# A change to a kernel

A Trainium2 kernel in raw Bass for eight cores. Each change is traced through the code before it is run; then its result is given, and at the end why.

## The reference

~~~python
import jax, jax.numpy as jnp
from jax import lax
import numpy as np
D_MODEL = 1024
BATCH = 8
SEQ = 2048
DEPTH = 4
DEC_BATCH = 8
DEC_SEQ = 64
PAST_LEN = 1024
CHUNK = 64
D_MIX = D_MODEL
D_POOL = D_MIX // 2
D_CONV = D_MIX - D_POOL
POOL_WINDOWS = (2, 4, 8, 16)
N_POOL_GROUPS = len(POOL_WINDOWS)
POOL_GROUP = D_POOL // N_POOL_GROUPS
POOL_STATE = max(POOL_WINDOWS) - 1
N_CONV_HEADS = 8
CONV_HEAD = D_CONV // N_CONV_HEADS
CONV_WIDTH = 3
D_FF = ((8 * D_MODEL // 3 + 127) // 128) * 128
D_IN = D_POOL + 3 * D_CONV
EPS = 1e-6
kernel_name = "hybrid_pool_shortconv_streaming_encoder_step"
def rmsnorm(x, g):
    xf = x.astype(jnp.float32)
    y = xf * lax.rsqrt(jnp.mean(xf * xf, axis=-1, keepdims=True) + EPS)
    return (y * g.astype(jnp.float32)).astype(x.dtype)
def head_rmsnorm(x, n_heads, g):
    b, t, c = x.shape
    xf = x.astype(jnp.float32).reshape(b, t, n_heads, c // n_heads)
    y = xf * lax.rsqrt(jnp.mean(xf * xf, axis=-1, keepdims=True) + EPS)
    return (y.reshape(b, t, c) * g.astype(jnp.float32)).astype(x.dtype)
def causal_dwconv(x, buf, w):
    t = x.shape[1]
    xp = jnp.concatenate([buf.astype(x.dtype), x], axis=1)
    y = sum(w[k] * xp[:, k:k + t] for k in range(CONV_WIDTH))
    return y, xp[:, -(CONV_WIDTH - 1):]
def multiscale_pool(v, buf, offset):
    b, t, c = v.shape
    L = POOL_STATE
    xp = jnp.concatenate([buf.astype(v.dtype), v], axis=1)
    cs = jnp.cumsum(xp.astype(jnp.float32), axis=1)
    cs0 = jnp.concatenate([jnp.zeros((b, 1, c), jnp.float32), cs], axis=1)
    pos = offset + jnp.arange(t)
    means = []
    for gi, w in enumerate(POOL_WINDOWS):
        sl = slice(gi * POOL_GROUP, (gi + 1) * POOL_GROUP)
        s = cs0[:, L + 1:L + 1 + t, sl] - cs0[:, L + 1 - w:L + 1 - w + t, sl]
        cnt = jnp.minimum(pos + 1, w).astype(jnp.float32)[None, :, None]
        means.append(s / cnt)
    mean = jnp.concatenate(means, axis=-1)
    out = (mean - v.astype(jnp.float32)).astype(v.dtype)
    return out, xp[:, -L:]
def layer(x, pool_buf, conv_buf, ffn_buf, offset, w_in, pool_mix, pool_scale, conv_w,
          g_pool_out, g_conv_out, w_out, g_pre_mix, g_post_mix, g_pre_ffn, g_post_ffn,
          w_up, ffn_conv_w, w_down):
    b, t, _ = x.shape
    h = rmsnorm(x, g_pre_mix)
    z = h @ w_in
    v = z[..., :D_POOL]
    gb = z[..., D_POOL:D_POOL + D_CONV]
    gc = z[..., D_POOL + D_CONV:D_POOL + 2 * D_CONV]
    u = z[..., D_POOL + 2 * D_CONV:]
    pooled, new_pool = multiscale_pool(v, pool_buf, offset)
    ya = jnp.einsum('btgc,gcd->btgd', pooled.reshape(b, t, N_POOL_GROUPS, POOL_GROUP),
                    pool_mix).reshape(b, t, D_POOL) * pool_scale
    conv_out, new_conv = causal_dwconv(gc * u, conv_buf, conv_w)
    yb = gb * conv_out
    mix = jnp.concatenate([head_rmsnorm(ya, N_POOL_GROUPS, g_pool_out),
                           head_rmsnorm(yb, N_CONV_HEADS, g_conv_out)], axis=-1) @ w_out
    x = x + rmsnorm(mix, g_post_mix)
    h = rmsnorm(x, g_pre_ffn)
    up, new_ffn = causal_dwconv(h @ w_up, ffn_buf, ffn_conv_w)
    f = (jax.nn.silu(up[..., :D_FF]) * up[..., D_FF:]) @ w_down
    x = x + rmsnorm(f, g_post_ffn)
    return x, new_pool, new_conv, new_ffn
def setup_inputs(seed: int = 0) -> dict:
    key = jax.random.key(seed)
    ks = jax.random.split(key, 24)
    f32 = jnp.float32
    def nrm(k, shape, scale):
        return jax.random.normal(k, shape, f32) * scale
    def gain(k, shape):
        return 1.0 + 0.02 * jax.random.normal(k, shape, f32)
    return {
        "x_prompt": nrm(ks[0], (BATCH, SEQ, D_MODEL), 1.0),
        "x_sample": nrm(ks[1], (DEC_BATCH, DEC_SEQ, D_MODEL), 1.0),
        "state_pool": nrm(ks[2], (DEPTH, DEC_BATCH, POOL_STATE, D_POOL), 1.0),
        "state_conv": nrm(ks[3], (DEPTH, DEC_BATCH, CONV_WIDTH - 1, D_CONV), 1.0),
        "state_ffn_conv": nrm(ks[4], (DEPTH, DEC_BATCH, CONV_WIDTH - 1, 2 * D_FF), 1.0),
        "w_in": nrm(ks[5], (DEPTH, D_MODEL, D_IN), D_MODEL ** -0.5),
        "pool_mix": nrm(ks[6], (DEPTH, N_POOL_GROUPS, POOL_GROUP, POOL_GROUP), POOL_GROUP ** -0.5),
        "pool_scale": gain(ks[7], (DEPTH, D_POOL)),
        "conv_w": nrm(ks[8], (DEPTH, CONV_WIDTH, D_CONV), CONV_WIDTH ** -0.5),
        "g_pool_out": gain(ks[9], (DEPTH, D_POOL)),
        "g_conv_out": gain(ks[10], (DEPTH, D_CONV)),
        "w_out": nrm(ks[11], (DEPTH, D_MIX, D_MODEL), D_MIX ** -0.5),
        "g_pre_mix": gain(ks[12], (DEPTH, D_MODEL)),
        "g_post_mix": gain(ks[13], (DEPTH, D_MODEL)),
        "g_pre_ffn": gain(ks[14], (DEPTH, D_MODEL)),
        "g_post_ffn": gain(ks[15], (DEPTH, D_MODEL)),
        "w_up": nrm(ks[16], (DEPTH, D_MODEL, 2 * D_FF), D_MODEL ** -0.5),
        "ffn_conv_w": nrm(ks[17], (DEPTH, CONV_WIDTH, 2 * D_FF), CONV_WIDTH ** -0.5),
        "w_down": nrm(ks[18], (DEPTH, D_FF, D_MODEL), D_FF ** -0.5),
        "g_final": gain(ks[19], (D_MODEL,)),
    }
def reference(x_prompt, x_sample, state_pool, state_conv, state_ffn_conv, w_in, pool_mix,
              pool_scale, conv_w, g_pool_out, g_conv_out, w_out, g_pre_mix, g_post_mix,
              g_pre_ffn, g_post_ffn, w_up, ffn_conv_w, w_down, g_final):
    bp = x_prompt.shape[0]
    dt = x_prompt.dtype
    xp, xs = x_prompt, x_sample
    pool_p, conv_p, ffn_p, pool_s, conv_s, ffn_s = [], [], [], [], [], []
    for l in range(DEPTH):
        weights = (w_in[l], pool_mix[l], pool_scale[l], conv_w[l], g_pool_out[l], g_conv_out[l],
                   w_out[l], g_pre_mix[l], g_post_mix[l], g_pre_ffn[l], g_post_ffn[l],
                   w_up[l], ffn_conv_w[l], w_down[l])
        xp, a, c, f = layer(xp,
                            jnp.zeros((bp, POOL_STATE, D_POOL), dt),
                            jnp.zeros((bp, CONV_WIDTH - 1, D_CONV), dt),
                            jnp.zeros((bp, CONV_WIDTH - 1, 2 * D_FF), dt),
                            0, *weights)
        pool_p.append(a); conv_p.append(c); ffn_p.append(f)
        xs, a, c, f = layer(xs, state_pool[l], state_conv[l], state_ffn_conv[l],
                            PAST_LEN, *weights)
        pool_s.append(a); conv_s.append(c); ffn_s.append(f)
    y_prompt = rmsnorm(xp, g_final)
    y_sample = rmsnorm(xs, g_final)
    return (y_prompt, y_sample,
            jnp.stack(pool_p), jnp.stack(conv_p), jnp.stack(ffn_p),
            jnp.stack(pool_s), jnp.stack(conv_s), jnp.stack(ffn_s))
~~~

## The kernel

This version passes the check below. Parts that the changes do not touch are left out, as marked.

~~~python
import numpy as np
from contextlib import ExitStack
import concourse.bass as bass
import concourse.mybir as mybir
from concourse.bass_utils import run_bass_kernel_spmd
F32 = mybir.dt.float32
BF16 = mybir.dt.bfloat16
ALU = mybir.AluOpType
AF = mybir.ActivationFunctionType
PE, ACT, DVE, POOL, SP = "pe", "act", "dve", "pool", "sp"
COMPUTE = (PE, ACT, DVE, POOL)
ENGINES = (PE, ACT, DVE, POOL, SP)
NCORES = 8
L = 4
D = 1024
KT = 8
DFF = 2816
NPAIR = 22
SEQ = 2048
DSEQ = 64
EPS = 1e-6
UNIT = 2048
# ... lines 23 to 28 stand in the diff
PBANK = 512
H0 = 32
NB0 = 1152
PR1 = 896
S1 = 912
NB1 = 976
class Buf:
    def __init__(self, name, t, width, psum=False):
        self.name = name
        self.t = t
        self.width = width
        self.recs = []
        self.psum = psum
# ... lines 42 to 45 left out
        self.eng = eng
# ... lines 47 to 49 left out
        self.kind = kind
        self.cost = cost
        self.group = group
        self.after = after
# ... lines 54 to 61 left out
class Item:
    __slots__ = ("eng", "ops", "cost", "prio", "succ", "need", "ready", "kind", "idx")
    def __init__(self, eng, kind, prio):
        self.eng = eng
        self.ops = []
        self.cost = 0.0
        self.prio = prio
        self.succ = []
        self.need = 0
        self.ready = 0.0
        self.kind = kind
        self.idx = 0
# ... lines 74 to 79 stand in the diff
        self.group = None
        self.ngroup = 0
    def begin(self):
        self.ngroup += 1
        self.group = self.ngroup
    def end(self):
        self.group = None
    def op(self, eng, fn, reads=(), writes=(), dma=False, cost=0.1, kind=None, after=()):
# ... lines 88 to 95 left out
        wr = [(b,) + span(b, lo, hi) for (b, lo, hi) in writes]
        for (b, lo, hi) in rd:
# ... lines 98 to 100 left out
        for (b, lo, hi) in wr:
# ... lines 102 to 104 left out
        for (b, lo, hi) in wr:
            b.recs = [r for r in b.recs if not (lo <= r[0] and r[1] <= hi)]
            b.recs.append((lo, hi, "w", o))
        for (b, lo, hi) in rd:
# ... lines 109 to 112 left out
    def schedule(self):
# ... lines 114 to 125 left out
        for it in items:
            pre = {}
            for o in it.ops:
                for d in o.deps:
                    pre[of[d.seq].idx] = True
                for d in o.after:
                    pre[of[d.seq].idx] = True
            pre.pop(it.idx, None)
            it.need = len(pre)
            for k in pre:
                items[k].succ.append(it)
# ... lines 137 to 143 stand in the diff
        cand = {}
# ... lines 145 to 152 stand in the diff
                    if it.kind == "w" and len(recent) >= 2:
                        s = max(s, recent[-2] - 1.5)
                    c = it.cost
                    if e == ACT and it.kind in ("silu", "root") and it.kind != table:
                        c += 1.4
                    if best is None or s + (0.02 if e == PE else 0.5 * c) < b_start:
                        best, b_start = it, s
# ... lines 160 to 162 left out
            it, s = cand[e]
            queue[e].remove(it)
            streams[e] += it.ops
            left -= 1
            stale.add(e)
            if it.ops[0].is_dma:
# ... lines 169 to 189 stand in the diff
                if e == ACT and it.kind in ("silu", "root"):
                    if it.kind != table:
                        c += 1.4
                    table = it.kind
                free[e] = s + c
                done = s + c
                lat = self.LAT[e]
# ... lines 197 to 203 stand in the diff
    def resolve(self):
        hist = {e: [] for e in (ACT, POOL, SP)}
        for e in ENGINES:
            for k, o in enumerate(self.streams[e]):
                o.pos = k
# ... lines 209 to 216 left out
        for e in ENGINES:
            for o in self.streams[e]:
                last = {}
                for d in o.deps:
                    if d.is_dma:
                        o.waits.append(d)
# ... lines 223 to 226 left out
                for d in last.values():
                    assert d.eng != e or d.pos < o.pos
                    d.signal = True
                    o.waits.append(d)
                if o.dma_prev is not None:
                    o.waits.append(o.dma_prev)
# ... lines 233 to 238 left out
    def emit(self, sems):
        tl = sems["tl"]
        dsem = sems["dma"]
        def run_stream(e, h):
            waited = {}
            for o in self.streams[e]:
                need = {}
                for d in o.waits:
                    if d.is_dma:
                        key = ("dma", d.eng, d.dma_sem)
                        val = d.dma_val
                        sem = dsem[d.eng][d.dma_sem]
                    else:
                        key = ("tl", d.eng)
                        val = d.count
                        sem = tl[d.eng]
# ... lines 255 to 263 left out
                if o.is_dma:
                    ins.then_inc(dsem[o.eng][o.dma_sem], 16)
                elif o.signal:
                    ins.then_inc(tl[o.eng], 1)
# ... lines 268 to 274 left out
class V:
    def __init__(self, b, off, n, dt, p=128):
        self.b = b
        self.off = off
        self.n = n
        self.dt = dt
        self.p = p
        if dt == F32:
            assert off + n <= b.width, (b.name, off, n, b.width)
            self.base = b.t[0:p, off:off + n]
        else:
            assert n % 2 == 0 and off + n // 2 <= b.width, (b.name, off, n, b.width)
            self.base = b.t[0:p, off:off + n // 2].bitcast(BF16)
    def ap(self, lo, hi):
        assert 0 <= lo < hi <= self.n, (self.b.name, lo, hi, self.n)
        return self.base[:, lo:hi]
    def r(self, lo, hi):
        assert 0 <= lo < hi <= self.n, (self.b.name, lo, hi, self.n)
        if self.dt == F32:
            return (self.b, self.off + lo, self.off + hi)
        return (self.b, self.off + lo // 2, self.off + (hi + 1) // 2)
    def rows(self, p):
        return self if p == self.p else V(self.b, self.off, self.n, self.dt, p)
def _fm(vec):
    return np.ascontiguousarray(vec.reshape(-1, 128).T)
def _unit(w, cols):
    k = w.shape[0] // 128
    u = w[:, cols].reshape(k, 128, len(cols)).transpose(1, 0, 2)
# ... lines 303 to 309 stand in the diff
    tab += [("d", i) for i in range(NPAIR // 2)]
    return tab
def pack_weights(w_in, w_out, w_up, w_down):
    tab = unit_table()
    out = np.empty((L, len(tab), 128, UNIT), np.float32)
    r = lambda base, j: np.arange(base + 128 * j, base + 128 * j + 128)
    for l in range(L):
        for q, (kind, i) in enumerate(tab):
# ... lines 318 to 339 left out
def build_nc():
    nc = bass.Bass("TRN2", target_bir_lowering=False)
    tab = unit_table()
    NU = len(tab)
    xp_d = nc.dram_tensor("xp", [SEQ, D], F32, kind="ExternalInput").ap()
    xs_d = nc.dram_tensor("xs", [DSEQ, D], F32, kind="ExternalInput").ap()
    stp_d = nc.dram_tensor("stp", [128, L * 4 * 15], F32, kind="ExternalInput").ap()
    stc_d = nc.dram_tensor("stc", [128, L * 4 * 2], F32, kind="ExternalInput").ap()
    stf_d = nc.dram_tensor("stf", [128, L * 44 * 4], F32, kind="ExternalInput").ap()
    vec_d = nc.dram_tensor("vecs", [128, NV], F32, kind="ExternalInput").ap()
    gain_d = nc.dram_tensor("gains", [L * 4 + 1, D], F32, kind="ExternalInput").ap()
    wts_d = nc.dram_tensor("wts", [L, NU, 128, UNIT], F32, kind="ExternalInput").ap()
    pm_d = nc.dram_tensor("pm", [L, 128, 512], F32, kind="ExternalInput").ap()
    yp_d = nc.dram_tensor("yp", [SEQ, D], F32, kind="ExternalOutput").ap()
    ys_d = nc.dram_tensor("ys", [DSEQ, D], F32, kind="ExternalOutput").ap()
# ... lines 355 to 357 left out
    G_PREM, G_POSTM, G_PREF, G_POSTF, G_FIN = 0, 1, 2, 3, 4 * L
    HW = H0 + NB0
    es = ExitStack()
    with es:
        def sbuf(name, n32):
            t = es.enter_context(nc.sbuf_tensor("sb_" + name, [128, n32], F32))
            return Buf(name, t, n32)
# ... lines 365 to 369 left out
        b_vec = sbuf("vec", NV)
        b_stp = sbuf("stp", L * 4 * 15)
        b_stc = sbuf("stc", L * 4 * 2)
        b_cv = sbuf("cv", L * 4 * 15)
        b_cc = sbuf("cc", L * 4 * 2)
# ... lines 375 to 380 stand in the diff
        R_N = 4 * NB0 + NPAIR * NB0 // 2
        b_r = sbuf("r", R_N)
        pst = es.enter_context(nc.psum_tensor("psum_all", [128, 8 * PBANK], F32))
        b_ps = Buf("ps", pst, 8 * PBANK, psum=True)
        sems = {"tl": {e: es.enter_context(nc.semaphore("tl_" + e)) for e in COMPUTE},
                "dma": {e: [es.enter_context(nc.semaphore("d_%s_%d" % (e, i))) for i in range(8)]
                        for e in (ACT, POOL, SP)}}
        P = Prog()
        xv = [V(b_x, i * D, D, F32) for i in range(9)]
        hv = [V(b_h, kt * HW // 2, HW, BF16) for kt in range(KT)]
        h3 = b_h.t[:, :].bitcast(BF16).rearrange("p (k c) -> p k c", k=KT)
        wslot = [V(b_w, s * UNIT // 2, UNIT, BF16) for s in range(NSLOT)]
        gv = {"post": V(b_g, 0, D, F32), "pre": V(b_g, D, D, F32), "tmp": V(b_tp, D, D, F32)}
        vec = V(b_vec, 0, NV, F32)
# ... lines 395 to 401 stand in the diff
        tmp = [V(b_tp, i * D, D, F32) for i in range(2)]
        junk = [V(b_tp, i * D, D, BF16) for i in range(2)]
        hst = [V(b_hs, i * 512, D, BF16) for i in range(2)]
        o = 0
        def take(n, cnt, dt=F32):
            nonlocal o
            w = n if dt == F32 else n // 2
            vs = [V(b_r, o + i * w, n, dt) for i in range(cnt)]
# ... lines 410 to 424 left out
        cat = [V(b_r, cat_off + kt * NB0 // 2, NB0, BF16) for kt in range(KT)]
        o = 0
        fa = take(NB0, 4)
        actv = take(NB0, NPAIR, BF16)
        assert o <= R_N, o
        def vcol(l, off):
            c = l * NV_L + off
# ... lines 432 to 445 stand in the diff
        def act_op(out_ap, out_rs, in_ap, in_rs, func, n, psum, scale=None, bias=None, accum=None, kind=None):
            kw = {}
            reads, writes = list(in_rs), list(out_rs)
            if scale is not None:
                if isinstance(scale, tuple):
                    kw["scale"] = scale[0]
                    reads.append(scale[1])
                else:
                    kw["scale"] = scale
            if bias is not None:
                kw["bias"] = bias[0]
                reads.append(bias[1])
            if accum is not None:
                kw["accum_out"] = accum[0]
                writes.append(accum[1])
            after = ()
            if kind is not None:
                after = order["root" if kind == "silu" else "silu"][-1:]
            ob = P.op(ACT, lambda h: h.activation(out=out_ap, in_=in_ap, func=func, **kw), reads=reads, writes=writes,
                      cost=t_act(n, psum, bias is not None or isinstance(scale, tuple)) + (0.19 if accum else 0.0),
                      kind=kind, after=after)
            if kind is not None:
                order[kind].append(ob)
        def act(out, in_, func, **kw):
            (ov, olo, ohi), (iv, ilo, ihi) = out, in_
            act_op(ov.ap(olo, ohi), [ov.r(olo, ohi)], iv.ap(ilo, ihi), [iv.r(ilo, ihi)], func, ihi - ilo, iv.b.psum, **kw)
        def tt(eng, out, in0, in1, op):
            (ov, olo, ohi), (av, alo, ahi), (bv, blo, bhi) = out, in0, in1
            oa, aa, ba = ov.ap(olo, ohi), av.ap(alo, ahi), bv.ap(blo, bhi)
            P.op(eng, lambda h: h.tensor_tensor(oa, aa, ba, op),
                 reads=[av.r(alo, ahi), bv.r(blo, bhi)], writes=[ov.r(olo, ohi)],
                 cost=t_dve(ohi - olo) if eng == DVE else t_pool(ohi - olo))
        def stt_op(oa, ors, aa, ars, scalar, ba, brs, op0, op1, n):
            reads = list(ars) + list(brs)
            if isinstance(scalar, tuple):
                sc = scalar[0]
                reads.append(scalar[1])
# ... lines 483 to 489 stand in the diff
                   bv.ap(blo, bhi), [bv.r(blo, bhi)], op0, op1, ohi - olo)
        def ts(out, in0, scalar, op):
            (ov, olo, ohi), (av, alo, ahi) = out, in0
            oa, aa = ov.ap(olo, ohi), av.ap(alo, ahi)
            sc, sr = scalar
            P.op(DVE, lambda h: h.tensor_scalar(oa, aa, sc, None, op), reads=[av.r(alo, ahi), sr],
                 writes=[ov.r(olo, ohi)], cost=0.12 + 0.0006 * (ohi - olo))
        def copy(eng, out_ap, out_r, in_ap, in_r):
            if eng == ACT:
                act_op(out_ap, [out_r], in_ap, [in_r], AF.Copy, 4, True)
            else:
                P.op(eng, lambda h: h.tensor_copy(out_ap, in_ap), reads=[in_r], writes=[out_r],
                     cost=0.3 if eng == POOL else 0.09)
        def vcopy(eng, out, in_):
            (ov, olo, ohi), (iv, ilo, ihi) = out, in_
            copy(eng, ov.ap(olo, ohi), ov.r(olo, ohi), iv.ap(ilo, ihi), iv.r(ilo, ihi))
        def memset(eng, out, val):
# ... lines 507 to 515 stand in the diff
                ring[0] += 1
            s = ring[0]
            ring[0] += n
            return [(s + i) % 8 for i in range(n)]
        memset(DVE, (ones128, 0, 128), 1.0 / 128)
        memset(DVE, (onesblk, 0, 128), 0.0)
        oa = onesblk.base[0:64, 0:64]
        P.op(DVE, lambda h: h.memset(oa, 1.0 / 64), writes=[onesblk.r(0, 128)])
# ... lines 524 to 541 stand in the diff
                done_upto = min(wstate["live"]) if wstate["live"] else wstate["used"]
                if q - NSLOT >= done_upto or (limit is not None and limit <= 0):
# ... lines 544 to 550 stand in the diff
        def next_unit(kind):
            q = wstate["used"]
            wstate["used"] += 1
            (_, ui) = wseq[q]
            assert tab[ui][0] == kind, (tab[ui], kind)
            wstate["live"].add(q)
            if wstate["issued"] <= q:
                issue_weights()
            assert wstate["issued"] > q
            return wslot[q % NSLOT], q
        def release(q):
            wstate["live"].discard(q)
            issue_weights()
        ss_ctr = [0]
        def ss_col(p):
            c = ss_ctr[0] % 32
# ... lines 567 to 606 stand in the diff
        def tiles_of(bi):
            ts_ = []
# ... lines 609 to 658 stand in the diff
                def z_mm(c, bank, j, ui, half):
                    ws = zu[j][ui][0]
                    a, n = H0 + c["a"], c["n"]
                    P.begin()
                    for kt in range(KT):
# ... lines 664 to 668 left out
                def z_part(j, ci, i):
# ... lines 670 to 697 left out
                    for k in range(j + 1):
# ... lines 699 to 701 left out
                        else:
                            ext = w - 2 * sh
                            dst = Tk[k]
                            tt(POOL, (dst, 16 - ext, 16 + n), (cur, off - ext, off + n),
                               (cur, off - ext - sh, off + n - sh), ALU.add)
# ... lines 707 to 712 stand in the diff
                    bu = zbank(0)
                    z_mm(c, bu, j, 1, 0)
                    tt(DVE, (cu, 2, 2 + n), (bu, 0, n), (gc, 0, n), ALU.mult)
# ... lines 716 to 729 stand in the diff
                        e = 2 + (n if bi == 0 else PR1 - a)
                        copy(POOL, b_cc.t[:, o2:o2 + 2], (b_cc, o2, o2 + 2), cu.ap(e - 2, e), cu.r(e - 2, e))
                        if samp:
                            e = 16 + n
                            copy(POOL, b_stp.t[:, o15:o15 + 15], (b_stp, o15, o15 + 15), v.ap(e - 15, e),
                                 v.r(e - 15, e))
# ... lines 736 to 776 stand in the diff
                            a, p = t["a"], t["p"]
                            P.begin()
                            for kt in (2 * ui, 2 * ui + 1):
                                for hf in range(2):
                                    c0_ = (kt % 2) * D + hf * 512
                                    mm((banks[2 * pk + hf], 0, 512), (lhs[kt], a, a + p), (ws, c0_, c0_ + 512),
                                       kt == 0, kt == nk - 1)
                            P.end()
# ... lines 785 to 795 stand in the diff
                    P.op(DVE, lambda h, o_=hc_ap, i_=hs_ap: h.tensor_copy(o_, i_),
                         reads=[hv[kt].r(H0 + NB0 - 2, H0 + NB0) for kt in range(KT)],
                         writes=[(b_hc, l * KT, l * KT + KT)])
                else:
                    hc_ap = b_hc.t[:, l * KT:l * KT + KT].bitcast(BF16).rearrange("p (k c) -> p k c", c=2)
                    hd_ap = h3[:, :, H0 - 2:H0]
                    P.op(DVE, lambda h, o_=hd_ap, i_=hc_ap: h.tensor_copy(o_, i_),
# ... lines 803 to 809 stand in the diff
                    for kt in range(KT):
                        mm((bank, lo, lo + n), (ws, kt * 256 + t_ * 128, kt * 256 + t_ * 128 + 128),
                           (hv[kt], H0 + a, H0 + a + n), kt == 0, kt == KT - 1)
                    P.end()
                def conv(dst, pieces, jt, state, tail):
# ... lines 815 to 867 left out
                def u_full(i, ws):
                    fs = []
                    for t_ in range(2):
# ... lines 871 to 886 left out
                        else:
                            ks = take_banks(2, True)
                            base = ks[0] * PBANK
                            u_mm(ws, t_, banks[ks[0]], 0, -2, 512)
                            u_mm(ws, t_, banks[ks[1]], 0, 510, NB1 - 510)
# ... lines 892 to 905 stand in the diff
                if last_layer and bi == 1:
                    dma(SP, offn_d, b_uo.t[:, :], reads=[(b_uo, 0, b_uo.width)])
                    for (bp_, bs_, dd) in ((b_cv, b_stp, opool_d), (b_cc, b_stc, oconv_d)):
                        for s, bb in enumerate((bp_, bs_)):
                            dma(SP, dd[s], bb.t[:, :], reads=[(bb, 0, bb.width)])
                boundary = last_layer and bi == 0
                if boundary:
                    load_gain("tmp", G_PREM)
                du = [next_unit("d") for _ in range(NPAIR // 2)]
                waiting = []
                groups = [[t] for t in tiles[:-NLAST]] + [tiles[-NLAST:]]
# ... lines 917 to 934 stand in the diff
        P.resolve()
        run = P.emit(sems)
        with nc.Block() as block:
            @block.sync
            def _(h):
                run(SP, h)
            @block.scalar
            def _(h):
# ... lines 943 to 997 left out
~~~

## The check

Each version is built for the chip and then run in the instruction-level simulator with its race detector on. The run must end, and the outputs must be finite and agree with the reference within bounds. A version can fail by a data race, a semaphore race, a deadlock, NaN or inf, wrong values, a read of memory that it has not written, or a refusal by the build. The simulator fills memory that was never written with NaN and refuses most reads of bytes that still belong to an earlier tile.

## Change 1, to the kernel above

~~~diff
--- before.py
+++ after.py
@@ -23,6 +23,8 @@
 NSLOT = 14
 NLEAD = 3
 NLAST = 2
+EARLY = (0, 2)
+ZORDER = (3, 2, 1, 0)
 V_PSCALE, V_GPOOL, V_GCONV, V_CW, V_FW = 0, 4, 8, 12, 24
 NV_L = 156
 NV = L * NV_L
@@ -74,6 +76,7 @@
 class Prog:
     DMA_RING = 8
     LOOK = {PE: 24, ACT: 48, DVE: 48, POOL: 40, SP: 24}
+    PE_SLACK = 1.0
     LAT = {PE: 0.25, ACT: 0.12, DVE: 0.10, POOL: 0.12, SP: 0.0}
     def __init__(self):
         self.ops = []
@@ -137,7 +140,7 @@
         queue = {e: [it for it in items if it.eng == e] for e in ENGINES}
         free = {e: 0.0 for e in ENGINES}
         table = "none"
-        link = {"w": 0.0, "t": 0.0, "d": 0.0}
+        link = 0.0
         streams = {e: [] for e in ENGINES}
         recent = []
         left = len(items)
@@ -145,8 +148,12 @@
         stale = set(ENGINES)
         while left:
             for e in stale:
-                best, b_start = None, 0.0
+                best, b_start, held = None, 0.0, False
                 for it in queue[e][:self.LOOK[e]]:
+                    if it.kind == "f":
+                        if held:
+                            continue
+                        held = True
                     if it.need:
                         continue
                     s = max(free[e], it.ready)
@@ -169,21 +176,16 @@
                 free[e] = s + (0.62 if e == POOL else 0.15)
                 k = it.kind
                 if k == "w":
-                    b = max(s + 1.6, link["w"])
-                    link["w"] = b + 3.2
-                    done = b + 4.2
+                    link = max(s + 1.6, link) + 3.1
+                    done = link + 1.3
                     recent.append(done)
                     stale.add(POOL)
                 elif k == "t":
-                    b = max(s + 1.0, link["t"])
-                    dur = 2.6 if link["w"] > b else 1.5
-                    link["t"] = b + dur
-                    done = b + dur + 0.9
+                    link = max(s + 0.8, link) + 1.5
+                    done = link + 0.8
                 else:
-                    b = max(s + 1.4, link["d"])
-                    dur = it.cost * (1.7 if link["w"] > b else 1.0)
-                    link["d"] = b + dur
-                    done = b + dur + 1.2
+                    link = max(s + 1.4, link) + it.cost
+                    done = link + 1.2
                 lat = 0.08
             else:
                 c = it.cost + (0.0 if e == PE else 0.04)
@@ -197,7 +199,8 @@
             for t in it.succ:
                 t.need -= 1
                 own = t.eng == e and not it.ops[0].is_dma
-                t.ready = max(t.ready, done + ((0.0 if e == PE else 0.06) if own else lat))
+                slack = self.PE_SLACK if t.eng == PE and t.kind == "mix" and not own else 0.0
+                t.ready = max(t.ready, done + slack + ((0.0 if e == PE else 0.06) if own else lat))
                 if t.need == 0:
                     stale.add(t.eng)
         self.streams = streams
@@ -303,7 +306,7 @@
     return u.reshape(128, k * len(cols))
 def unit_table():
     tab = []
-    for j in range(4):
+    for j in ZORDER:
         tab += [("z", 2 * j), ("z", 2 * j + 1)]
     tab += [("o", i) for i in range(4)]
     tab += [("u", i) for i in range(NPAIR)]
@@ -375,6 +378,7 @@
         b_uo = sbuf("uo", L * 44 * 4)
         b_hc = sbuf("hc", L * KT)
         b_cst = sbuf("cst", 128 + 1 + 64 + 3)
+        b_id = sbuf("id", 64)
         b_ss = sbuf("ss", 32)
         b_tp = sbuf("tp", 2 * D)
         b_hs = sbuf("hs", 2 * 512)
@@ -395,7 +399,9 @@
         pmbuf = V(b_pm, 0, 512, BF16)
         ones128 = V(b_cst, 0, 128, BF16)
         onesblk = V(b_cst, 64, 128, BF16)
+        ident = V(b_id, 0, 128, BF16)
         epsv = V(b_cst, 128, 1, F32)
+        halfv = V(b_cst, 193, 1, F32)
         invc = [V(b_cst, 129 + 16 * g, 16, F32) for g in range(4)]
         banks = [V(b_ps, k * PBANK, PBANK, F32) for k in range(8)]
         bankpair = [V(b_ps, k * 2 * PBANK, 2 * PBANK, F32) for k in range(4)]
@@ -432,14 +438,15 @@
             return vec.ap(c, c + 1), vec.r(c, c + 1)
         def t_act(n, psum, ptr):
             return (0.165 if psum else 0.205) + 0.00084 * n + (0.1 if ptr else 0.0)
-        def t_dve(n):
-            return 0.08 + 0.05 * (n > 64) + 0.00113 * n
+        def t_dve(n, near=False):
+            return 0.15 if n <= 64 else (0.17 + 0.00163 * n if near else 0.17 + 0.00109 * n)
         def t_pool(n):
             return 0.2 if n <= 32 else 0.1 + 0.0023 * n
+        mixing = [False]
         def mm(out, lhsT, rhs, start, stop):
             (ov, olo, ohi), (lv, llo, lhi), (rv, rlo, rhi) = out, lhsT, rhs
             oa, la, ra = ov.rows(lhi - llo).ap(olo, ohi), lv.ap(llo, lhi), rv.ap(rlo, rhi)
-            P.op(PE, lambda h: h.matmul(oa, la, ra, start=start, stop=stop),
+            P.op(PE, lambda h: h.matmul(oa, la, ra, start=start, stop=stop), kind="mix" if mixing[0] else None,
                  reads=[lv.r(llo, lhi), rv.r(rlo, rhi)], writes=[ov.r(olo, ohi)],
                  cost=max(0.07, ((ohi - olo) / 2.4 + 2.5) / 1000))
         order = {"silu": [], "root": []}
@@ -483,7 +490,7 @@
             else:
                 sc = scalar
             P.op(DVE, lambda h: h.scalar_tensor_tensor(oa, aa, sc, ba, op0, op1), reads=reads, writes=list(ors),
-                 cost=t_dve(n))
+                 cost=t_dve(n, n <= 512 and not ars[0][0].psum))
         def stt(out, in0, scalar, in1, op0, op1):
             (ov, olo, ohi), (av, alo, ahi), (bv, blo, bhi) = out, in0, in1
             stt_op(ov.ap(olo, ohi), [ov.r(olo, ohi)], av.ap(alo, ahi), [av.r(alo, ahi)], scalar,
@@ -507,9 +514,9 @@
             (ov, olo, ohi) = out
             oa = ov.ap(olo, ohi)
             P.op(eng, lambda h: h.memset(oa, val), writes=[ov.r(olo, ohi)], cost=0.12)
-        def dma(eng, out_ap, in_ap, reads=(), writes=(), cost=2.0, kind="d"):
+        def dma(eng, out_ap, in_ap, reads=(), writes=(), cost=2.0, kind="d", after=()):
             P.op(eng, lambda h: h.dma_start(out=out_ap, in_=in_ap), reads=list(reads), writes=list(writes), dma=True,
-                 cost=cost, kind=kind)
+                 cost=cost, kind=kind, after=after)
         ring = [0]
         def take_banks(n, even=False):
             if even and ring[0] % 2:
@@ -524,18 +531,26 @@
         ob = onesblk.base[64:128, 64:128]
         P.op(DVE, lambda h: h.memset(ob, 1.0 / 64), writes=[onesblk.r(0, 128)])
         memset(DVE, (epsv, 0, 1), EPS)
+        memset(DVE, (halfv, 0, 1), -0.5)
         for g in range(4):
             w = 2 << g
             memset(DVE, (invc[g], 0, 16), 1.0)
             for t in range(min(w - 1, 16)):
                 memset(DVE, (invc[g], t, t + 1), float(w) / (t + 1))
+        memset(DVE, (ident, 0, 128), 1.0)
+        ida = ident.ap(0, 128)
+        P.op(POOL, lambda h: h.affine_select(ida, ida, [[1, 128]], ALU.is_equal, 0.0, base=0, channel_multiplier=-1),
+             reads=[ident.r(0, 128)], writes=[ident.r(0, 128)], cost=0.6)
         hz = h3[:, :, H0 - 2:H0]
         P.op(DVE, lambda h: h.memset(hz, 0.0), writes=[hv[kt].r(H0 - 2, H0) for kt in range(KT)])
-        def load_gain(slot, row):
+        def load_gain(slot, row, kind="d"):
             g = gv[slot]
-            dma(SP, g.ap(0, D), gain_d[row:row + 1, :].broadcast_to([128, D]), writes=[g.r(0, D)], cost=2.0)
+            dma(SP, g.ap(0, D), gain_d[row:row + 1, :].broadcast_to([128, D]), writes=[g.r(0, D)], cost=1.8,
+                kind=kind, after=turned)
         wseq = [(l, ui) for blk in range(2) for l in range(L) for ui in range(NU)]
         wstate = {"issued": 0, "used": 0, "live": set()}
+        turned = []
+        wgate = {}
         def issue_weights(limit=None):
             while wstate["issued"] < len(wseq):
                 q = wstate["issued"]
@@ -544,7 +559,7 @@
                     break
                 (l, ui) = wseq[q]
                 sv = wslot[q % NSLOT]
-                dma(POOL, sv.ap(0, UNIT), wts_d[l, ui], writes=[sv.r(0, UNIT)], kind="w")
+                dma(POOL, sv.ap(0, UNIT), wts_d[l, ui], reads=wgate.pop(q, ()), writes=[sv.r(0, UNIT)], kind="w" if q >= NSLOT else "f", cost=3.1, after=turned)
                 wstate["issued"] += 1
                 if limit is not None:
                     limit -= 1
@@ -567,40 +582,68 @@
             ss_ctr[0] += 1
             v = V(b_ss, c, 1, F32, p)
             return v.ap(0, 1), v.r(0, 1), v
-        def rstd_tok(src, p, jk):
+        def rstd_tok(src, p, used, eng=ACT):
             a1, r1, v1 = ss_col(p)
-            act((jk.rows(p), 0, D), src, AF.Square, accum=(a1, r1))
+            (sv, slo, shi) = src
+            if isinstance(used, V):
+                oj, rj, sj = used.rows(p).ap(0, D), [used.r(0, D)], sv.ap(slo, shi)
+            else:
+                (vs, lo) = used
+                w0, st = vs[0].off, vs[1].off - vs[0].off
+                oj = vs[0].b.t[0:p, w0:w0 + 8 * st].bitcast(BF16).rearrange("p (k c) -> p k c", k=8)[:, :, lo:lo + 128]
+                rj = [v.r(lo, lo + 128) for v in vs[:8]]
+                sj = sv.ap(slo, shi).rearrange("p (k c) -> p k c", k=8)
+            act_op(oj, rj, sj, [sv.r(slo, shi)], AF.Square, D, sv.b.psum, scale=1.0 / 32, accum=(a1, r1))
             a2, r2, v2 = ss_col(p)
+            if eng == POOL:
+                tt(POOL, (v2, 0, 1), (v1, 0, 1), (epsv.rows(p), 0, 1), ALU.add)
+                tt(POOL, (v2, 0, 1), (v2, 0, 1), (halfv.rows(p), 0, 1), ALU.pow)
+                return (a2, r2)
             ev = epsv.rows(p)
-            act((v2, 0, 1), (v1, 0, 1), AF.Ln, scale=1.0 / D, bias=(ev.ap(0, 1), ev.r(0, 1)), kind="root")
+            act((v2, 0, 1), (v1, 0, 1), AF.Ln, bias=(ev.ap(0, 1), ev.r(0, 1)), kind="root")
             act((v2, 0, 1), (v2, 0, 1), AF.Exp, scale=-0.5, kind="root")
             return (a2, r2)
         hst_ctr = [0]
-        def pre_tile(t, gslot):
+        def pre_tile(t, gslot, used, eng=ACT, pair=None):
             p = t["p"]
             x = xv[t["x"]].rows(p)
-            rs = rstd_tok((x, 0, D), p, junk[t["k"]])
-            hb = hst[hst_ctr[0] % 2].rows(p)
+            k = hst_ctr[0] % 2
             hst_ctr[0] += 1
+            hb = hst[k].rows(p)
+            rs = rstd_tok((x, 0, D), p, used, eng)
             stt((hb, 0, D), (x, 0, D), rs, (gv[gslot].rows(p), 0, D), ALU.mult, ALU.mult)
             a = H0 + t["a"]
-            src, dst = hb.ap(0, D), h3[:, :, a:a + p]
-            P.op(SP, lambda h: h.dma_start_transpose(out=dst, in_=src), reads=[hb.r(0, D)],
-                 writes=[hv[kt].r(a, a + p) for kt in range(KT)], dma=True, kind="t")
-        def final_tile(t, gslot, dst):
+            dst, wr = h3[:, :, a:a + p], [hv[kt].r(a, a + p) for kt in range(KT)]
+            if pair is not None:
+                mixing[0] = True
+                P.begin()
+                for kt in range(KT):
+                    mm((pair[kt // 4], kt % 4 * 128, kt % 4 * 128 + p), (hb, kt * 128, kt * 128 + 128), (ident.rows(p), 0, p),
+                       True, True)
+                P.end()
+                mixing[0] = False
+                o = pair[0].off
+                src = pst[:, o:o + 2 * PBANK].rearrange("p (k c) -> p k c", k=KT)[:, :, 0:p]
+                act_op(dst, wr, src, [(b_ps, o, o + 2 * PBANK)], AF.Copy, KT * p, True)
+                return
+            src = hb.ap(0, D)
+            turned.append(P.op(SP, lambda h: h.dma_start_transpose(out=dst, in_=src), reads=[hb.r(0, D)],
+                               writes=wr, dma=True, kind="t"))
+            del turned[:-1]
+        def final_tile(t, gslot, dst, used):
             p = t["p"]
             x = xv[t["x"]].rows(p)
-            rs = rstd_tok((x, 0, D), p, junk[t["k"]])
+            rs = rstd_tok((x, 0, D), p, used)
             stt((x, 0, D), (x, 0, D), rs, (gv[gslot].rows(p), 0, D), ALU.mult, ALU.mult)
             dma(SP, dst, x.ap(0, D), reads=[x.r(0, D)], cost=1.5)
         tmp_ctr = [0]
-        def post_tile(t, pk, add_eng, ntmp=2):
+        def post_tile(t, pk, used, add_eng, ntmp=2):
             p = t["p"]
             f = bankpair[pk].rows(p)
-            t["k"] = tmp_ctr[0] % ntmp
+            k = tmp_ctr[0] % ntmp
             tmp_ctr[0] += 1
-            rs = rstd_tok((f, 0, D), p, junk[t["k"]])
-            tv = tmp[t["k"]].rows(p)
+            rs = rstd_tok((f, 0, D), p, used)
+            tv = tmp[k].rows(p)
             stt((tv, 0, D), (f, 0, D), rs, (gv["post"].rows(p), 0, D), ALU.mult, ALU.mult)
             x = xv[t["x"]].rows(p)
             tt(add_eng, (x, 0, D), (x, 0, D), (tv, 0, D), ALU.add)
@@ -609,50 +652,60 @@
             n, t0 = (NB0, 0) if bi == 0 else (PR1, NB0)
             for i in range(n // 128):
                 a = t0 + 128 * i
-                ts_.append(dict(x=i, a=128 * i, p=128, k=i % 2, src=xp_d[a:a + 128, :], dst=yp_d[a:a + 128, :]))
+                ts_.append(dict(x=i, a=128 * i, p=128, src=xp_d[a:a + 128, :], dst=yp_d[a:a + 128, :]))
             if bi == 1:
-                ts_.append(dict(x=7, a=S1, p=64, k=0, src=xs_d[:, :], dst=ys_d[:, :]))
+                ts_.append(dict(x=7, a=S1, p=64, src=xs_d[:, :], dst=ys_d[:, :]))
             return ts_
-        def load_x(t):
+        def load_x(t, gate=(), kind="f"):
             x = xv[t["x"]].rows(t["p"])
-            dma(SP, x.ap(0, D), t["src"], writes=[x.r(0, D)], cost=1.6)
+            dma(SP, x.ap(0, D), t["src"], reads=gate, writes=[x.r(0, D)], cost=1.6, kind=kind)
         btiles = [tiles_of(0), tiles_of(1)]
-        load_x(btiles[0][0])
-        load_gain("pre", G_PREM)
+        first = btiles[0]
+        def xr(i):
+            return xv[i].r(0, 1)
+        def sr(i):
+            return wslot[i].r(0, 2)
+        load_x(first[0])
+        load_gain("pre", G_PREM, "f")
+        load_x(first[1])
+        load_x(first[2])
+        wgate.update({0: (xr(first[1]["x"]),), 4: (xr(first[4]["x"]),), 6: (xr(first[7]["x"]),)})
         issue_weights(2)
-        for t in btiles[0][1:3]:
+        dma(POOL, pmbuf.ap(0, 512), pm_d[0], writes=[pmbuf.r(0, 512)], cost=0.8, kind="f")
+        issue_weights(2)
+        dma(SP, vec.ap(0, NV), vec_d, writes=[vec.r(0, NV)], cost=1.0, kind="f")
+        load_x(first[3], (sr(2),))
+        for t in first[4:6]:
             load_x(t)
-        dma(POOL, pmbuf.ap(0, 512), pm_d[0], writes=[pmbuf.r(0, 512)], cost=0.8)
-        dma(SP, vec.ap(0, NV), vec_d, writes=[vec.r(0, NV)], cost=1.0)
+        issue_weights(2)
+        load_x(first[6], (sr(4),))
+        for t in first[7:]:
+            load_x(t)
+        for bb, dd in ((b_stp, stp_d), (b_stc, stc_d), (b_uo, stf_d)):
+            dma(SP, bb.t[:, :], dd, writes=[(bb, 0, bb.width)], cost=1.0, kind="f")
         v3 = b_vec.t[:, :].rearrange("p (l c) -> p l c", l=L)
         sg, sp_ = v3[:, :, V_GPOOL:V_GPOOL + 4], v3[:, :, V_PSCALE:V_PSCALE + 4]
-        for t in btiles[0][:3]:
-            pre_tile(t, "pre")
+        for i, t in enumerate(first[:3]):
+            pre_tile(t, "pre", junk[i % 2], ACT, [banks[2 * i], banks[2 * i + 1]])
         P.op(DVE, lambda h: h.tensor_tensor(sg, sg, sp_, ALU.mult), reads=[vec.r(0, NV)], writes=[vec.r(0, NV)])
-        late_pre = []
-        def first_loads():
-            issue_weights()
-            for t in btiles[0][3:]:
-                load_x(t)
-            for bb, dd in ((b_stp, stp_d), (b_stc, stc_d), (b_uo, stf_d)):
-                dma(SP, bb.t[:, :], dd, writes=[(bb, 0, bb.width)], cost=1.0)
-        late_pre += [(t, "pre") for t in btiles[0][3:]]
+        late_pre = [(t, "pre", True) for t in first[3:]]
         CH = [[dict(a=0, n=384), dict(a=384, n=384), dict(a=768, n=384)],
               [dict(a=0, n=512), dict(a=512, n=464)]]
-        started = False
         for bi in range(2):
             tiles = btiles[bi]
             chunks = CH[bi]
             nb = NB0 if bi == 0 else NB1
             for l in range(L):
                 last_layer = l == L - 1
-                zu = [[next_unit("z"), next_unit("z")] for j in range(4)]
+                zu = {j: [next_unit("z"), next_unit("z")] for j in ZORDER}
+                ou = [next_unit("o") for _ in range(4)]
                 if ring[0] % 2:
                     ring[0] += 1
                 zr = [(ring[0] + i) % 8 for i in range(8)]
                 zc = [0, 0, 0]
-                def zbank(kind, zr=zr, zc=zc):
-                    base, n = ((0, 4), (4, 2), (6, 2))[kind]
+                zlay = [((0, 4), (4, 2), (6, 2))]
+                def zbank(kind, zr=zr, zc=zc, zlay=zlay):
+                    base, n = zlay[0][kind]
                     k = zr[base + zc[kind] % n]
                     zc[kind] += 1
                     return banks[k]
@@ -707,6 +760,7 @@
                             cur, off = dst, 16
                     if bi == 0 and ci == 0:
                         tt(POOL, (tf, 0, 16), (tf, 0, 16), (invc[j], 0, 16), ALU.mult)
+                    stt((po, 0, n), (tf, 0, n), 1.0 / w, (v, 16, 16 + n), ALU.mult, ALU.subtract)
                     bg = zbank(0)
                     z_mm(c, bg, j, 0, 1)
                     act((gc, 0, n), (bg, 0, n), AF.Copy)
@@ -716,14 +770,13 @@
                     if samp:
                         q = 2 + S1 - 2 - a
                         copy(DVE, cu.ap(q, q + 2), cu.r(q, q + 2), b_stc.t[:, o2:o2 + 2], (b_stc, o2, o2 + 2))
-                    ts((cav, 0, n), (cu, 2, 2 + n), vcol(l, V_CW + 8 + j), ALU.mult)
+                    act((cav, 0, n), (cu, 2, 2 + n), AF.Copy, scale=vcol(l, V_CW + 8 + j))
                     bb = zbank(0)
                     z_mm(c, bb, j, 1, 1)
                     for k, sh in ((1, 1), (0, 2)):
                         stt((cav, 0, n), (cu, 2 - sh, 2 - sh + n), vcol(l, V_CW + 4 * k + j), (cav, 0, n),
                             ALU.mult, ALU.add)
                     tt(DVE, (cav, 0, n), (bb, 0, n), (cav, 0, n), ALU.mult)
-                    stt((po, 0, n), (tf, 0, n), 1.0 / w, (v, 16, 16 + n), ALU.mult, ALU.subtract)
                     if lastc:
                         e = 16 + (n if bi == 0 else PR1 - a)
                         copy(POOL, b_cv.t[:, o15:o15 + 15], (b_cv, o15, o15 + 15), v.ap(e - 15, e), v.r(e - 15, e))
@@ -736,41 +789,27 @@
                             e = 2 + n
                             copy(POOL, b_stc.t[:, o2:o2 + 2], (b_stc, o2, o2 + 2), cu.ap(e - 2, e), cu.r(e - 2, e))
                     bp = zbank(1)
+                    mixing[0] = True
                     mm((bp, 0, n), (pmbuf, j * 128, j * 128 + 128), (po, 0, n), True, True)
+                    mixing[0] = False
                     act((sp, 0, n), (bp, 0, n), AF.Square, scale=vcol(l, V_PSCALE + j))
                     act((sc, 0, n), (cav, 0, n), AF.Square)
                     b1 = zbank(2)
+                    mixing[0] = True
                     mm((b1, 0, n), (onesblk, 0, 128), (sc, 0, n), True, True)
+                    mixing[0] = False
                     act((rc, 0, n), (b1, 0, n), AF.Ln, bias=eps_b(), kind="root")
                     act((rc, 0, n), (rc, 0, n), AF.Exp, scale=-0.5, kind="root")
                     stt((cat[4 + j], a, a + n), (cav, 0, n), vcol(l, V_GCONV + j), (rc, 0, n), ALU.mult, ALU.mult)
                     b2 = zbank(2)
+                    mixing[0] = True
                     mm((b2, 0, n), (ones128, 0, 128), (sp, 0, n), True, True)
+                    mixing[0] = False
                     act((rp, 0, n), (b2, 0, n), AF.Ln, bias=eps_b(), kind="root")
                     act((rp, 0, n), (rp, 0, n), AF.Exp, scale=-0.5, kind="root")
                     stt((cat[j], a, a + n), (bp, 0, n), vcol(l, V_GPOOL + j), (rp, 0, n), ALU.mult, ALU.mult)
-                i = 0
-                for ci in range(len(chunks)):
-                    for j in range(4):
-                        z_part(j, ci, i)
-                        i += 1
-                        if not started:
-                            started = True
-                            first_loads()
-                        for _ in range(2):
-                            if late_pre:
-                                t, gs = late_pre.pop(0)
-                                pre_tile(t, gs)
-                        if ci == len(chunks) - 1:
-                            for (_, q) in zu[j]:
-                                release(q)
-                    if ci == 0:
-                        assert not late_pre
-                        load_gain("post", 4 * l + G_POSTM)
-                        load_gain("pre", 4 * l + G_PREF)
-                ring[0] = zr[0]
-                def tile_mm(ts_, lhs, nk, units, relq=None):
-                    pks = [take_banks(2, True)[0] // 2 for _ in ts_]
+                def tile_mm(ts_, lhs, nk, units, relq=None, pk=None):
+                    pks = [pk if pk is not None else take_banks(2, True)[0] // 2 for _ in ts_]
                     for ui in range(nk // 2):
                         ws, q = units[ui]
                         for t, pk in zip(ts_, pks):
@@ -785,11 +824,38 @@
                         if relq:
                             release(q)
                     return pks
-                ou = [next_unit("o") for _ in range(4)]
-                for ti, t in enumerate(tiles):
-                    pk, = tile_mm([t], cat, KT, ou, ti == len(tiles) - 1)
-                    post_tile(t, pk, POOL)
-                    pre_tile(t, "pre")
+                todo = list(tiles)
+                def out_tile(pk=None):
+                    t = todo.pop(0)
+                    pk, = tile_mm([t], cat, KT, ou, pk=pk)
+                    post_tile(t, pk, (cat, t["a"]), DVE if len(todo) < 2 else POOL)
+                    pre_tile(t, "pre", (cat, t["a"]), POOL)
+                i = 0
+                for ci in range(len(chunks)):
+                    lastc = ci == len(chunks) - 1
+                    if lastc:
+                        zlay[0] = ((0, 4), (4, 1), (5, 1))
+                    for nj, j in enumerate(ZORDER):
+                        z_part(j, ci, i)
+                        i += 1
+                        for _ in range(2):
+                            if late_pre:
+                                t, gs, te = late_pre.pop(0)
+                                pre_tile(t, gs, junk[len(late_pre) % 2], ACT, [zbank(0), zbank(0)] if te else None)
+                        if lastc:
+                            for (_, q) in zu[j]:
+                                release(q)
+                            if nj >= EARLY[bi]:
+                                out_tile(zr[6] // 2)
+                    if ci == 0:
+                        assert not late_pre
+                        load_gain("post", 4 * l + G_POSTM, "d" if bi or l else "f")
+                        load_gain("pre", 4 * l + G_PREF)
+                ring[0] = zr[0]
+                while todo:
+                    out_tile()
+                for (_, q) in ou:
+                    release(q)
                 if bi == 0:
                     hc_ap = b_hc.t[:, l * KT:l * KT + KT].bitcast(BF16).rearrange("p (k c) -> p k c", c=2)
                     hs_ap = h3[:, :, H0 + NB0 - 2:H0 + NB0]
@@ -803,7 +869,7 @@
                          reads=[(b_hc, l * KT, l * KT + KT)],
                          writes=[hv[kt].r(H0 - 2, H0) for kt in range(KT)])
                 if l + 1 < L or bi == 0:
-                    dma(POOL, pmbuf.ap(0, 512), pm_d[(l + 1) % L], writes=[pmbuf.r(0, 512)], cost=0.8)
+                    dma(POOL, pmbuf.ap(0, 512), pm_d[(l + 1) % L], writes=[pmbuf.r(0, 512)], cost=0.8, after=turned)
                 load_gain("post", 4 * l + G_POSTF)
                 def u_mm(ws, t_, bank, lo, a, n):
                     P.begin()
@@ -892,14 +958,15 @@
                             conv(f, [(0, 1, NB1, base)], jt, base + S1, base + PR1 - 78)
                         fs.append(f)
                     gate(i, fs[0], fs[1], 0, nb)
-                lead = [next_unit("u") for _ in range(NLEAD)]
+                nlead = NLEAD + bi
+                lead = [next_unit("u") for _ in range(nlead)]
                 for ci in range(len(ubound)):
-                    for i in range(NLEAD):
+                    for i in range(nlead):
                         u_lead(i, lead[i][0], ci)
                         if ci == len(ubound) - 1:
                             release(lead[i][1])
                 load_gain("pre", (4 * (l + 1) + G_PREM) if not last_layer else G_FIN)
-                for i in range(NLEAD, NPAIR):
+                for i in range(nlead, NPAIR):
                     ws, wq = next_unit("u")
                     u_full(i, ws)
                     release(wq)
@@ -917,18 +984,18 @@
                 for gi, grp in enumerate(groups):
                     pks = tile_mm(grp, actv, NPAIR, du, gi == len(groups) - 1)
                     for t, pk in zip(grp, pks):
-                        post_tile(t, pk, DVE, ntmp=1 if boundary else 2)
+                        post_tile(t, pk, (actv, t["a"]), DVE, ntmp=1 if boundary else 2)
                         if not last_layer:
-                            pre_tile(t, "pre")
+                            pre_tile(t, "pre", (actv, t["a"]))
                             continue
-                        final_tile(t, "pre", t["dst"])
+                        final_tile(t, "pre", t["dst"], (actv, t["a"]))
                         if boundary and t["x"] < len(btiles[1]):
-                            load_x(btiles[1][t["x"]])
-                            waiting.append((dict(btiles[1][t["x"]], k=0), "tmp"))
+                            load_x(btiles[1][t["x"]], kind="d")
+                            waiting.append((btiles[1][t["x"]], "tmp"))
                             if len(waiting) > 2:
-                                pre_tile(*waiting.pop(0))
+                                pre_tile(*waiting.pop(0), junk[0])
                 if boundary:
-                    late_pre += waiting
+                    late_pre += [(t, gs, False) for (t, gs) in waiting]
                     hz1 = h3[:, :, H0 + PR1:H0 + S1]
         assert wstate["used"] == len(wseq), (wstate, len(wseq))
         P.schedule()
~~~

### Trace

1. The diff in order.
- Constants `EARLY`, `ZORDER`; `PE_SLACK`, a single `link`, a "held" rule for kind "f", slack for kind "mix": cost model and scheduling order.
- `unit_table` in `ZORDER`.
- New `b_id` (64 words), `ident`, `halfv` at `b_cst` word 193.
- `t_dve` and `mm` kind; `dma(after=)`; `affine_select` on `ident`; `load_gain` and the weight DMAs take `after=turned`; `wgate` adds reads.
- `rstd_tok` gets `used` as scratch and a POOL path; `pre_tile` gets `used`, `eng`, `pair`; `final_tile` and `post_tile` get `used`.
- The start-up loads are reordered; `late_pre` becomes triples with `junk[len(late_pre) % 2]`.
- `zu` becomes a dict, `ou` is taken earlier, `zlay` is added, the `po` stt moves up, `cav` starts on ACT, mixing flags are set.
- `out_tile` runs inside the last chunk; `nlead`; boundary `waiting` pairs lose `k=0`.

2. New constants and operands. `b_cst` is 128+1+64+3 = 196 words. `invc` covers 129..192, so `halfv` at 193 is free and is written by `memset(DVE, (halfv, 0, 1), -0.5)` before any use. `ident` is 128 bf16 in 64 words, set to 1.0 and then masked on POOL except where column minus partition is 0. Both sit in SBUF, which GpSimd may touch. Closed.

3. Is the rstd arithmetic unchanged? Square with `scale=1.0 / 32` sums x²/1024, which is the mean for D = 1024. Ln then drops its `1.0 / D` and adds `EPS` by bias. The POOL path adds eps and raises to -0.5 on [p,1] SBUF values. The two agree.

4. PE transpose. For tile 0, `pair` is banks 0 and 1; kt = 0..7 writes columns `kt % 4 * 128` of `pair[kt // 4]`, so 8 × 128 words fill 1024 words from `pair[0].off`. `lhsT` is [128,128] and `rhs` is identity, giving the transpose. Each matmul has start=True. The Trainium skill, on PSUM, says `first_mm` clears bits over the bank and not data, so finished neighbours stay. The ACT copy reads exactly `o..o+1024`, all written. Tiles 1 and 2 use banks 2-3 and 4-5.

5. Are the late pairs adjacent? `[zbank(0), zbank(0)]` needs an even `zc[0]`. The printed part of `z_part` takes `bg`, `bu` and `bb`; the take for v, between `z_part`'s start and the pool sums, is in left-out lines. The z unit pair has four halves, (0,0),(0,1),(1,0),(1,1), and three are visible, so four takes per part fit. With four takes, zc is 4, 6, then 12 and so on: always even and paired within the group of four. `ring` is made even first. Nothing printed contradicts this.

6. Early output tiles. For bi = 0 the last chunk is 768..1151; `EARLY` 0 gives four out tiles, x = 0..3, covering `cat` columns 0..511, which chunks 0 and 1 finished. For bi = 1, `EARLY` 2 gives two tiles, columns 0..255, inside chunk 0. They use banks `zr[6]`, `zr[7]`, and `zlay` moves kinds 1 and 2 to single banks `zr[4]` and `zr[5]`. `pre_tile` overwrites `hv` columns 0..511 while remaining z parts read from 768 or 512 on; for bi = 1, columns 0..255 against 512 on. No overlap. The scratch written into `cat` columns a..a+127 comes after the matmuls that read them, and it is declared in `rj`.

7. Weight slots. Live units are 8 z plus 4 o = 12, below `NSLOT` 14. z units are released in `ZORDER`, the order in which the table issues them, and `assert tab[ui][0] == kind` sees z,z,...,o. Packing iterates `unit_table()`, so data follows. The o units are released after `todo` is empty. Closed.

8. `after=turned` passes a list that is mutated later by `turned.append` and `del turned[:-1]`. If the Op held that same list, every gated DMA would name the last transpose. `self.after = after` is printed, but the body of `Prog.op` that hands the value over is left out, so whether it is copied is not visible. Undecided on the printed lines.

9. Scratch in `late_pre`. Question: can `junk[len(late_pre) % 2]` touch live bytes? The definitions: `junk = [V(b_tp, i * D, D, BF16) for i in range(2)]` puts `junk[1]` at `b_tp` words 1024..1535. `"tmp": V(b_tp, D, D, F32)` puts the gain at words 1024..2047. The two overlap in 512 words.
- bi = 0: six tiles use "pre", which lies in `b_g`. `junk[1]` does no harm there.
- Boundary, l = 3 and bi = 0: `load_gain("tmp", G_PREM)` fills words 1024..2047. `post_tile` runs with `ntmp=1`, keeping to `tmp[0]`. Tiles x = 0..7 are appended to `waiting`; from the third on, one is popped and runs with `junk[0]`, words 0..511. Eight appends make six pops, leaving x = 6 and x = 7.

10. Those two join `late_pre` as `(t, gs, False)` with gs = "tmp". At bi = 1, l = 0, first `z_part`: `late_pre.pop(0)` takes x = 6 and the list then has length 1, so `used` is `junk[1 % 2]` = `junk[1]`. In `pre_tile`, `rstd_tok` runs first and its Square writes `oj` = `junk[1]` on all 128 partitions, words 1024..1535. Only afterwards does `stt` read `gv[gslot]`, words 1024..2047. The write is declared, so the stt is ordered after it and reads the overwritten words on every schedule. The removed form carried `k=0` in the dict, which selected `junk[0]`.

11. Values. Each of the first 512 gains is now two packed bf16 squares (x/32)², read as one float32: finite, positive, around 1e-3 rather than about 1. Tile x = 6 (prompt rows 1920..2047) gets half its h nearly zero. Next, x = 7 pops with length 0 and uses `junk[0]`, but reads the same spoiled gain on 64 partitions: the whole sample batch. No reload of "tmp" stands between.

12. Remaining places. `actv` scratch covers columns of the tile just multiplied, in its first 8 views; the grouped last two tiles have separate columns. `nlead` 4 at bi = 1 takes in-order u units and stays within 14 slots.

13. Weighing: the overwritten gain is certain in any schedule, is ordered by tracked dependencies and so is no race, and stays finite. The list aliasing in step 8 would stop the build earlier, but rests on unseen lines. The forecast is that the run ends with sample outputs and the last prompt rows far from the reference.

Verdict before the run: it gives wrong values (chance of passing: 4 in 100).

### Result

The version gave wrong values.

~~~text
output 0 (8, 2048, 1024): relative error 2.509e-01 (under 2e-2 is asked for); farthest at (6, 1957, 234): 2.87192702293396 for -2.3999228477478027
output 1 (8, 64, 1024): relative error 9.979e-01 (under 2e-2 is asked for); farthest at (6, 42, 354): -3.0363032817840576 for 2.217595100402832
output 2 (4, 8, 15, 512): relative error 8.438e-01 (under 2e-2 is asked for); farthest at (3, 6, 5, 499): -3.3895339965820312 for 1.6487510204315186
output 3 (4, 8, 2, 512): relative error 1.093e+00 (under 2e-2 is asked for); farthest at (3, 7, 1, 294): 8.039669036865234 for 0.35673266649246216
output 4 (4, 8, 2, 5632): relative error 8.953e-01 (under 2e-2 is asked for); farthest at (3, 2, 1, 3454): 1.1046028137207031 for -3.8112761974334717
output 5 (4, 8, 15, 512): relative error 8.358e-01 (under 2e-2 is asked for); farthest at (3, 2, 7, 27): -1.9091322422027588 for 2.8379509449005127
output 6 (4, 8, 2, 512): relative error 1.049e+00 (under 2e-2 is asked for); farthest at (3, 3, 0, 133): -8.118854522705078 for 0.6451328992843628
output 7 (4, 8, 2, 5632): relative error 8.650e-01 (under 2e-2 is asked for); farthest at (3, 6, 0, 11): 1.8348523378372192 for -2.538595199584961
~~~

## Trying a fix

Steps 9 to 11 found this fault. The message fits: output 0 is farthest at row 1957, inside rows 1920 to 2047, its 2.509e-01 is about the square root of 1/16, and output 1 is wrong throughout at 9.979e-01. Scratch must avoid the live "tmp" gain.

~~~diff
--- before.py
+++ after.py
@@ -842,5 +842,5 @@
                             if late_pre:
                                 t, gs, te = late_pre.pop(0)
-                                pre_tile(t, gs, junk[len(late_pre) % 2], ACT, [zbank(0), zbank(0)] if te else None)
+                                pre_tile(t, gs, junk[0 if gs == "tmp" else len(late_pre) % 2], ACT, [zbank(0), zbank(0)] if te else None)
                         if lastc:
                             for (_, q) in zu[j]:
~~~

Both carried tiles now square into `b_tp` words 0 to 511, while the gain keeps words 1024 to 2047. The declared writes order the reuse of `junk[0]`, and no memory or bank is added. The tiles that read "pre" keep alternating. The schedule may move slightly, and a smaller fault in left-out lines could still hide behind these errors, but the size of output 0's error points to one bad tile. Chance of passing: 90 in 100.

The patched version passed the check.

The pass confirms that the carried tiles needed scratch outside the "tmp" gain; the patched version was not run on a chip. The patch cures the fault. It gives up only the alternation for the tiles x = 6 and x = 7, which now share `junk[0]`; the six tiles that read "pre" still alternate. No other place needs mending: the boundary call `pre_tile(*waiting.pop(0), junk[0])` already avoids the gain.

## Why change 1 failed

A declared write into an overlapping view is ordered before the later read, but order does not keep the bytes: the read gets the new ones. The rule comes from the code, so a chip would likewise compute wrong values (not run). Before the change, `dict(btiles[1][t["x"]], k=0)` carried the choice of `junk[0]` along with each waiting tile.

The trace in hindsight. The forecast was right. Step 10 decided it, after step 9 had set the words of `junk[1]` beside those of the gain; the count of appends and pops in step 9 and the rows in step 11 hold on a recount.

Step 5 rested on the left-out take for v, and step 8 on the left-out body of `Prog.op`. The failing version's run reached its outputs, so `after=turned` did not stop the build. The patched version keeps those lines, and the bank pairs of step 5, unchanged, and passed.

To carry over. When a change replaces a per-tile scratch choice by an expression, compute the index for every caller's last entries and compare the chosen words with each other view of the same buffer live then, here a gain parked beside the scratch.
